# A change to a kernel

A Trainium2 kernel in Tile. Each change is traced through the code before it is run; then its result is given, and at the end why.

## The inputs

From the reference program:

~~~python
D_MODEL = 1024
BATCH = 1
SEQ = 256
DEPTH = 2
N_MIXERS = 4
F32 = jnp.float32
ROPE_THETA = 10000.0
DEEPNORM_ALPHA = (2.0 * DEPTH) ** 0.25
DEEPNORM_BETA = (8.0 * DEPTH) ** -0.25
LN_EPS = 1e-5
NEG_INF = -1e30
D_FF = ((8 * D_MODEL + 3 * 256 - 1) // (3 * 256)) * 256
RWKV_HEAD_DIM = 64
RWKV_HEADS = D_MODEL // RWKV_HEAD_DIM
RWKV_LORA_DECAY = 64
RWKV_LORA_ICLR = 64
RWKV_LORA_GATE = 128
RWKV_GN_EPS = 64e-5
GDN_HEAD_DIM = 128
GDN_HEADS = D_MODEL // GDN_HEAD_DIM
GDN_CONV = 4
GDN_CHUNK = 64
GDN_QKV = 3 * GDN_HEADS * GDN_HEAD_DIM
GDN_PROJ = 4 * GDN_HEADS * GDN_HEAD_DIM + 2 * GDN_HEADS
DIFF_HEADS = 8
DIFF_HEAD_DIM = D_MODEL // (2 * DIFF_HEADS)
ATTN_Q_BLOCK = 128
SWA_HEAD_DIM = 64
SWA_Q_HEADS = D_MODEL // SWA_HEAD_DIM
SWA_KV_HEADS = SWA_Q_HEADS // 8
SWA_WINDOW = 128
SWA_QKV = (SWA_Q_HEADS + 2 * SWA_KV_HEADS) * SWA_HEAD_DIM
N_META = 16
BLOCK = 128
SSD_HEADS = 8
SSD_HEAD_DIM = 64
SSD_D = SSD_HEADS * SSD_HEAD_DIM
SSD_GROUPS = 2
SSD_STATE = 64
def setup_inputs(seed=0):
    out = dict(first_inputs(seed))
    for name, value in second_inputs(seed + 1).items():
        if name != "x":
            out[name + "_2"] = value
    return out
def setup_inputs(seed=0):
    import zlib
    import numpy as np
    out = dict(_drawn_inputs(seed))
    spreads = {}
    factors = {'rwkv_w1': 8.0,
     'rwkv_w2': 8.0,
     'rwkv_a0': 5.752,
     'rwkv_k_k': 4.178,
     'rwkv_gn_g': 8.0,
     'rwkv_gn_b': 8.0,
     'gdn_norm_g': 8.0,
     'conv_b_2': 6.205,
     'd_skip_2': 8.0,
     'ssd_norm_g_2': 7.804,
     'fox_f_b_2': 27.984,
     'mla_q_norm_g_2': 8.0,
     'mla_kv_norm_g_2': 8.0}
    for name, (base, spread) in spreads.items():
        noise = np.random.default_rng([zlib.crc32(name.encode()), seed]).standard_normal(out[name].shape)
        drawn = base * np.exp(spread * noise) if base else spread * noise
        out[name] = jnp.asarray(drawn.astype(out[name].dtype))
    for name, factor in factors.items():
        out[name] = (out[name] * factor).astype(out[name].dtype)
    return out
~~~

## The kernel

This version passes the check below. Parts that the changes do not touch are left out, as marked.

~~~python
import math
from itertools import islice
from contextlib import ExitStack, contextmanager, nullcontext
import numpy as np
import concourse.bass as bass
import concourse.tile as tile
from concourse import mybir
from concourse.bass import ts
F32 = mybir.dt.float32
F32R = mybir.dt.float32r
AF = mybir.ActivationFunctionType
ALU = mybir.AluOpType
# ... lines 13 to 15 left out
NCH = 8
NFF = 22
# ... lines 18 to 20 left out
class Net:
# ... lines 22 to 67 left out
    def split(self, pool, name, src, T, tag=None):
        tag = tag or name
        h = pool.tile([128, T], F32R, name=name + "h", tag=tag + "h")
        l = pool.tile([128, T], F32R, name=name + "l", tag=tag + "l")
        self.split_to(h, l, src)
        return h, l
    def raw(self, name, g, n=1024, col=0):
        r = self.rawp.tile([128, n], F32, name="wr", padded_shape=[128, 1024])
        with self.tc.issue_after(self.first) if self.first is not None else nullcontext():
# ... lines 77 to 86 left out
    def wblock(self, name, g, kc=NCH):
        tiles = [self.weight(name, g * ((kc + 7) // 8) + i, min(8, kc - 8 * i) * 128) for i in range((kc + 7) // 8)]
        def f(k):
            h, l = tiles[k // 8]
            return h[:, ts(k % 8, 128)], l[:, ts(k % 8, 128)]
        return f
    def project(self, name, blocks, xs, T, per, cut=lambda g: 0):
        mm = self.nc.tensor.matmul
        nxt, late = self.wblock(name, blocks[0][0]), None
        for i, (g, done) in enumerate(blocks):
            w = nxt
            if i + 1 < len(blocks):
                nxt = self.wblock(name, blocks[i + 1][0])
            t0 = cut(g)
            o = self.ps("pj", T - t0)
            c = 0
            for k in range(NCH):
                wh, wl = w(k)
                for a, b in ((wh, xs[k][0]), (wh, xs[k][1]), (wl, xs[k][0])):
                    mm(o, a, b[:, t0:], start=(c == 0), stop=(c == 23))
                    c += 1
                    if c % per == 0 and c < 24:
                        if late:
                            late()
                            late = None
                        yield
            late = done(o)
            yield
        if late:
            late()
    def mm3(self, outs, ws, xs, kfirst=False, order=None):
        mm = self.nc.tensor.matmul
        K = len(xs)
        order = list(order if order is not None else range(K))
        if kfirst:
            for i, k in enumerate(order):
                for o, w in zip(outs, ws):
                    wh, wl = w(k)
                    mm(o, wh, xs[k][0], start=(i == 0), stop=False)
                    mm(o, wl, xs[k][0], start=False, stop=False)
            for o, w in zip(outs, ws):
                for i, k in enumerate(order):
                    mm(o, w(k)[0], xs[k][1], start=False, stop=(i == K - 1))
        else:
            for o, w in zip(outs, ws):
                for i, k in enumerate(order):
                    wh, wl = w(k)
                    mm(o, wh, xs[k][0], start=(i == 0), stop=False)
                    mm(o, wh, xs[k][1], start=False, stop=False)
                for i, k in enumerate(order):
                    mm(o, w(k)[1], xs[k][0], start=False, stop=(i == K - 1))
    def lnexp(self, after=None):
        with self.tc.issue_after(after.ins) if after is not None else nullcontext():
            self.nc.scalar.preload_act_table_set("natural_log_exp_and_others")
    def layer_norm(self, psums, xs, scale, eps, g, b, T, t_, split=None, front=None, slow=True, direct=0):
        nc, ap = self.nc, self.actp
        d = []
        mean = self.ps("S", T)
        msq = self.ps("S", T)
        q = [None] * NCH
        def squares(k):
            q[k] = t_("q")
            nc.scalar.activation(q[k], d[k], AF.Square)
            for i, (ps, a, t) in enumerate(((mean, sa, d), (msq, qa, q))):
                if i < direct:
                    nc.tensor.matmul(ps, self.ones1k, t[k], start=(k == 0), stop=(k == NCH - 1))
                elif 0 < k < NCH - 1:
                    nc.vector.tensor_tensor(a, t[0] if k == 1 else a, t[k], op=ADD)
# ... lines 155 to 160 stand in the diff
                nc.scalar.activation(m0, m0p, AF.Copy, scale=8.0)
                nc.vector.tensor_tensor(d[0], d[0], m0, op=SUB)
                for i in range(1, NCH if slow else 1):
                    nc.vector.tensor_tensor(xs[i], xs[i], m0, op=SUB)
                squares(0)
            r = ap.tile([128, T], F32, name=f"r{k}", padded_shape=[128, T2])
            nc.vector.scalar_tensor_tensor(r, ps, scale(k) if callable(scale) else scale, xs[k], op0=MUL, op1=ADD)
            d.append(r)
            if k:
                if not slow:
                    nc.vector.tensor_tensor(r, r, m0, op=SUB)
                squares(k)
        for ps, a, b_ in ((mean, sa, d[-1]), (msq, qa, q[-1]))[direct:]:
            nc.tensor.matmul(ps, self.ones1k, a, start=True, stop=False)
            nc.tensor.matmul(ps, self.ones1k, b_, start=False, stop=True)
        for _ in range(self.keep):
            nc.tensor.matmul(self.ps("pt", T), self.ones1k, d[-1], start=True, stop=True)
        m2, v, R = t_("m2"), t_("v"), t_("y")
        nc.scalar.activation(m2, mean, AF.Square)
        nc.vector.scalar_tensor_tensor(v, msq, eps, m2, op0=ADD, op1=SUB)
        nc.scalar.activation(v, v, AF.Ln)
        nc.scalar.activation(R, v, AF.Exp, scale=-0.5)
        sub = lambda k: nc.vector.tensor_tensor(d[k], d[k], mean, op=SUB)
        for k in range(4):
# ... lines 185 to 191 stand in the diff
                nc.vector.tensor_tensor(sp[k][1][:, :f], front[:, k], sp[k][0][:, :f].bitcast(F32), op=SUB)
        u = []
        for k in range(NCH):
            nc.vector.tensor_tensor(d[k], d[k], R, op=MUL)
            if k < 4:
                sub(k + 4)
            xn.append(ap.tile([128, f + T], F32, name=f"x{k}", padded_shape=[128, T2]))
            if split is not None:
                sp.append([ap.tile([128, f + T], F32R, name=f"s{k}{q}", padded_shape=[128, T2]) for q in "hl"])
                if f:
                    nc.scalar.copy(sp[k][0][:, :f], front[:, k])
                nc.scalar.activation(sp[k][0][:, f:], d[k], AF.Identity, scale=gs(k), bias=bs(k))
                u.append(t_("u") if split else xn[k][:, f:])
                nc.scalar.activation(u[k], d[k], AF.Identity, scale=gs(k), bias=bs(k))
                if k > 1:
                    parts(k - 2)
            else:
                nc.scalar.activation(xn[k], d[k], AF.Identity, scale=g(k), bias=b(k))
            if f:
                nc.gpsimd.tensor_copy(xn[k][:, :f], front[:, k])
        if split is not None:
# ... lines 213 to 220 stand in the diff
        with (self.psum(pj=5, S=2, pt=1) if own_psum else nullcontext()), self.tc.tile_pool(name="hid", bufs=1) as hp, self.tc.tile_pool(name="ft", bufs=2) as fp:
            hs = []
            def evac(gp, up, j):
                sg = fp.tile([128, T], F32, name="sg")
                self.last = nc.scalar.activation(sg, gp, AF.Silu)
                hh = fp.tile([128, T], F32, name="hh")
                nc.vector.tensor_tensor(hh, sg, up, op=MUL)
                hs.append(self.split(hp, f"h{j}", hh, T))
            for j in range(0, NFF, 2):
                ws = [self.wblock(wi, 2 * j + q) for q in range(4)]
                outs = [self.ps("pj", T) for _ in range(4)]
                self.mm3(outs, ws, sp, kfirst=(j == 0))
# ... lines 233 to 246 stand in the diff
        nc, cp, I = net.nc, net.cp, net.I
        self.mask = cst.tile([128, 3, T2], F32, name="amask")
        nc.sync.dma_start(self.mask, I["amask"])
        self.rope = cst.tile([128, 2, T2], F32, name="rope")
        nc.sync.dma_start(self.rope, I["rope"])
        self.tri = cst.tile([128, 128], F32, name="tri")
        nc.sync.dma_start(self.tri, I["tri"])
        self.ones = cst.tile([128, T2], F32, name="onest")
        nc.vector.memset(self.ones, 1.0)
        self.o256 = cst.tile([128, 128], F32, name="o256")
        nc.vector.memset(self.o256, 1.0 / 256)
        self.o128 = cst.tile([128, 128], F32, name="o128")
        nc.vector.memset(self.o128, 1.0 / 128)
        self.nid = cst.tile([64, 64], F32, name="nid")
        nc.vector.tensor_scalar(self.nid, net.ident[0:64, 0:64], -1.0, None, op0=MUL)
        self.identR = cst.tile([128, 128], F32R, name="identR")
        nc.scalar.copy(self.identR, net.ident)
    def rsq(self, y, ms, eps):
        nc = self.n.nc
        nc.scalar.activation(y, ms, AF.Ln, bias=self.n.consts[eps])
        nc.scalar.activation(y, y, AF.Exp, scale=-0.5)
        return y
    def mixer(self, l, xs, sp, f0):
        n, nc, P = self.n, self.n.nc, self.n.P
        T, TQ = T2, T2 - f0
        tc = self.n.tc
        with ExitStack() as es:
            es.enter_context(n.psum(pj=2, pt=1, yp=1, bc=1, S=2, sy=1))
            kp = es.enter_context(tc.tile_pool(name="mk", bufs=1))
            tp = es.enter_context(tc.tile_pool(name="mt", bufs=2))
            win = f"w_in{l}"
            kt = lambda name, w=T, dt=F32: kp.tile([128, w], dt, name=name)
            tt_ = lambda name, w=T, bufs=1: tp.tile([128, w], F32, name=name, bufs=bufs)
            pj = lambda: n.ps("pj", T)
            mm = nc.tensor.matmul
            outs = [n.ps(t, T) for t in ("pj", "pj", "yp", "bc")]
            n.mm3(outs, [n.wblock(win, i) for i in range(4)], sp, kfirst=True)
            pa, pckv, pB, pC = outs
            cum = kt("cum")
            cumh = kp.tile([64, T], F32R, name="cumh")
            cuml = kp.tile([64, T], F32R, name="cuml")
            tokq = kp.tile([128, 3, 8], F32, name="tokq")
            toks = kp.tile([128, 3, 72], F32, name="toks")
            K = kp.tile([128, 4, T], F32, name="mlaK")
            Q = kp.tile([128, 4, T], F32, name="mlaQ")
            def gates():
                mcol = kp.tile([64, 1], F32, name="mcol")
                nc.scalar.activation(mcol, P(f"alog{l}")[0:64], AF.Exp)
                nc.vector.tensor_scalar(mcol, mcol, -1.0, None, op0=MUL)
                z = tt_("spz")[0:64]
                nc.vector.tensor_scalar(z, pa[0:64], P(f"fab{l}")[0:64], P("sgn")[0:64], op0=ADD, op1=MUL)
                kr1 = tt_("kr1", bufs=2)
                kr2 = tt_("kr2", bufs=2)
                nc.vector.tensor_tensor(kr1[64:96], pa[64:96], self.rope[64:96, 0], op=MUL)
                nc.vector.tensor_tensor(kr2[64:96], pa[96:128], self.rope[96:128, 0], op=MUL)
                e = tt_("spe")[0:64]
                nc.scalar.activation(e, z, AF.Abs)
                nc.scalar.activation(e, e, AF.Exp, scale=-1.0)
                lw = tt_("kr1", bufs=2)[0:64]
                nc.scalar.activation(lw, e, AF.Ln, bias=1.0)
                nc.vector.tensor_tensor(K[64:96, 0], kr1[64:96], kr2[64:96], op=ADD)
                for h in range(1, 4):
                    nc.scalar.copy(K[64:96, h], K[64:96, 0])
                yield
                w1 = tt_("kr2", bufs=2)[0:64]
# ... lines 312 to 323 left out
                for i, (t0, tn) in enumerate(FQT[1:]):
# ... lines 325 to 328 left out
                for i, (t0, tn) in enumerate(STT):
# ... lines 330 to 339 left out
            def rms_in(chunks, ones, g, name, tags, out, w=T):
# ... lines 341 to 350 left out
                for i, q in enumerate(sq):
# ... lines 352 to 354 left out
                for i, r in enumerate(raws):
                    nc.vector.scalar_tensor_tensor(r, r, g(i), y, op0=MUL, op1=MUL)
                    out.append(n.split(kp, f"{name}{i}", r, w, tag=tags[i]))
# ... lines 358 to 381 left out
            def take_v(c):
                def done(o):
# ... lines 384 to 386 left out
                    for i, (t0, tn) in enumerate(FQT):
# ... lines 388 to 394 left out
            def heads():
# ... lines 396 to 403 left out
                for i, (t0, tn) in enumerate(FQT):
# ... lines 405 to 427 left out
            def states():
# ... lines 429 to 434 left out
                for g in range(2):
                    row = []
                    r = slice(64 * g, 64 * g + 64)
                    for i, (s0, sn) in enumerate(STT):
                        ps = n.ps("sy", T - s0)
                        mm(ps[:sn], Bn[r, s0:s0 + sn], Cn[r, s0:T], start=True, stop=True)
                        c = kp.tile([128, T - s0], F32, name=f"cb{g}_{i}")
# ... lines 442 to 449 left out
            def attend(c, q, k, v, fox):
# ... lines 451 to 453 left out
                def score(hh, i):
# ... lines 455 to 460 left out
                    S = n.ps("S", T)
# ... lines 462 to 479 left out
                    nc.scalar.activation(t[:qn, :kn], t[:qn, :kn], AF.Exp, scale=-1.0, bias=mn[:qn, 0:1], accum_out=mn[:qn, 1:2])
# ... lines 481 to 509 left out
                for u in range(len(units) + 2):
# ... lines 511 to 516 left out
                    if u == len(units) + 1:
                        key = (4 if fox else 6) + c
                        ys[key] = n.split(kp, f"yo{key}", yp[:, f0:], TQ)
# ... lines 520 to 536 left out
            def ssd():
                for i, (s0, sn) in enumerate(STT):
# ... lines 539 to 554 left out
                for c in range(4):
                    yp = n.ps("sy", T)
                    ysum[c] = kt(f"ys{c}")[:, :TQ]
                    for hh in range(2):
                        h = 2 * c + hh
                        bc = bcast(h)
                        for i, (s0, sn) in enumerate(STT):
# ... lines 562 to 579 left out
            def norms(gidx):
# ... lines 581 to 588 left out
                for e_ in range(2):
                    c = 2 * gidx + e_
                    nc.vector.scalar_tensor_tensor(ysum[c], ysum[c], P(f"ssdg{l}", c), y, op0=MUL, op1=MUL)
                    ys[c] = n.split(kp, f"yo{c}", ysum[c], TQ)
            def chain(*gens):
                for g in gens:
                    yield from g
            def when(ready, gen):
                while not ready():
                    yield
                yield from gen()
            have = set()
            def marked(i, done):
                def f(o):
                    done(o)
                    have.add(i)
                return f
            blocks = [(4, pcq.append), (5, pcq.append)] + [(12 + c, take_x(c)) for c in range(4)] + fox_blocks[0] + fox_blocks[1] + [(16 + c, take_z(c)) for c in range(4)]
            blocks = [(g, marked(g, done)) for g, done in blocks]
            run_spread((gates(), 6, 0, 0.142), (latents(), 7, 0, 0.15), (states(), 10, 0.088, 0.409), (when(lambda: len(cqn) > 1, heads), 9, 0.15, 0.3),
                       (n.project(win, blocks, sp, T, 8, lambda g: f0 if g in (4, 5, 6, 7) or g > 15 else 0), 384 // 8, 0, 1),
                       (chain(when(lambda: "q" in have, lambda: mla(0)), mla(1), when(lambda: 10 in have, lambda: fox(0)), when(lambda: 11 in have, lambda: fox(1))), 24 if f0 else 28, 0.307, 0.874),
                       (when(lambda: 15 in have and "s" in have, ssd), 33, 0.565, 0.919))
            order = [6, 7, 4, 0, 1, 5, 2, 3]
            xin = [ys[k] for k in range(8)]
            got, ahead = {}, []
            def out(k):
                if k not in got:
                    m = 4 if k == 0 else 2
                    outs = [n.ps(t, TQ) for t in ("pj", "pj", "yp", "bc")[:m]]
                    ws = ahead.pop() if ahead else [n.wblock(f"w_out{l}", k + i) for i in range(m)]
                    for a, b in ((0, 5), (5, 8)) if k == 0 else ((0, 8),):
                        for o, w in zip(outs, ws):
                            for i in range(a, b):
                                wh, wl = w(order[i])
                                h, lo = xin[order[i]]
                                mm(o, wh, h, start=(i == 0), stop=False)
                                mm(o, wh, lo, start=False, stop=False)
                                mm(o, wl, h, start=False, stop=(i == 7))
                    if k + m < NCH:
                        ahead.append([n.wblock(f"w_out{l}", k + m + i) for i in range(2)])
                    got.update({k + i: o for i, o in enumerate(outs)})
                return got[k]
            return n.layer_norm(out, [x[:, f0:] for x in xs], ISQ2, 0.5e-5, lambda k: P(f"ln2_g{l}", k), lambda k: P(f"ln2_b{l}", k), TQ,
                                lambda nm: tp.tile([128, TQ], F32, padded_shape=[128, T], name=nm, tag={"m0": "spz", "sa": "kr1", "qa": "kr2", "q": "rq", "m2": "spe", "v": "ckb", "y": "ckb"}[nm],
                                                   bufs=2 if nm not in ("m0", "m2") else 1), (), slow=False)
    def layer(self, l, xs, sp, last):
        n, P = self.n, self.n.P
        T = T2
        xs, sp = n.ffn(f"ffn1_in{l}", f"ffn1_out{l}", xs, sp, 0.5 * ISQ2, 0.5e-5,
                       lambda k: P(f"ln1_g{l}", k), lambda k: P(f"ln1_b{l}", k), T)
        f0 = META if last else 0
        xs, sp = self.mixer(l, xs, sp, f0)
        return n.ffn(f"ffn2_in{l}", f"ffn2_out{l}", xs, sp, 0.5 * ISQ2, 0.5e-5,
                     lambda k: P(f"ln3_g{l}", k), lambda k: P(f"ln3_b{l}", k), T - f0, None if last else ())
def run_together(*gens):
    live = [[g, n, 0] for g, n in gens if g is not None]
    while live:
        e = min(live, key=lambda e: (e[2] + 1) / e[1])
        try:
            next(e[0])
            e[2] += 1
        except StopIteration:
            live.remove(e)
def run_spread(*gens):
    live = [[g, n, a, b, 0] for g, n, a, b in gens]
    while live:
        e = min(live, key=lambda e: e[2] + (e[3] - e[2]) * (e[4] + 1) / e[1])
        try:
            next(e[0])
            e[4] += 1
        except StopIteration:
# ... lines 661 to 667 stand in the diff
    def mod_tile(self, l, part):
        m = self.mod[l, part] = self.modp.tile([128, 8], F32, name=f"mod{l}_{part}", bufs=1)
        return m
    def mod_out(self, l, part, g, pm):
        nc, m, c = self.n.nc, self.mod[l, part], slice(4 * g, 4 * g + 4)
        b = self.n.P(f"ada_b{l}", part * 8, 8)
        if part in (0, 3):
            nc.vector.tensor_tensor(m[:, c], pm, b[:, c], op=ADD)
        else:
            nc.vector.scalar_tensor_tensor(m[:, c], pm, 1.0, b[:, c], op0=ADD, op1=ADD)
            if part in (2, 5):
                nc.vector.tensor_scalar(m[:, c], m[:, c], ISQ2, None, op0=MUL)
    def adas(self, todo, pool, after=None, ring=None):
        n, nc = self.n, self.n.nc
        def out(l, part, g, acc):
            pm = n.ps("pt", 4)
            for j in range(4):
                nc.tensor.matmul(pm[:, j:j + 1], acc[:, ts(j, 128)], self.onecol, start=True, stop=True)
            self.mod_out(l, part, g, pm)
        held = None
        if callable(after):
            after = after()
        for l, part in todo:
            self.mod_tile(l, part)
            for g in range(2):
                acc = pool.tile([128, 512], F32, name="adacc", bufs=2)
                for q in range(4):
                    r = (ring or self.adap).tile([128, 1024], F32, name="adar")
                    with n.tc.issue_after(after) if after is not None else nullcontext():
                        nc.sync.dma_start(r, n.I[f"ada{l}"][part * 8 + g * 4 + q])
                    after = None
                    for k in range(2):
                        c = self.cond[:, 2 * q + k:2 * q + k + 1]
                        if q == k == 0:
                            nc.vector.tensor_scalar(acc, r[:, ts(k, 512)], c, None, op0=MUL)
                        else:
                            nc.vector.scalar_tensor_tensor(acc, r[:, ts(k, 512)], c, acc, op0=MUL, op1=ADD)
                    if q == 1 and held:
                        out(*held)
                    yield
                held = l, part, g, acc
        yield
        out(*held)
    def ada_start(self, pool, xs):
        n, nc = self.n, self.n.nc
        zero = pool.tile([128, 128], F32, name="zero0")
        nc.vector.memset(zero, 0.0)
        for part in range(2):
            self.mod_tile(0, part)
        loads = []
        for g in range(2):
            for part in range(2):
                for q in range(4):
                    r = pool.tile([128, 1024], F32, name=f"ada{g}{part}{q}")
                    self.last_load = nc.sync.dma_start(r, n.I["ada0"][part * 8 + g * 4 + q]).ins
                    loads.append(r)
            for k in range(4 * g, 4 * g + 4):
                with n.tc.issue_after(self.last_load):
                    self.last_load = nc.sync.dma_start(xs[k], n.I["x"][k]).ins
        held = None
        for g in range(2):
            for part in range(2):
                pm = n.ps("S" if part else "C", 4)
                nc.tensor.matmul(pm, zero, zero[:, 0:4], start=True, stop=False)
                acc = pool.tile([128, 512], F32, name="adacc0", bufs=2)
# ... lines 733 to 757 left out
    def affine(self, l, j):
        n, nc, P = self.n, self.n.nc, self.n.P
        m, q = (l, 3) if j == 0 else (l + 1, 0)
        sh, sc = self.mod[m, q], self.mod[m, q + 1]
        gs = self.modp.tile([128, 8], F32, name="ags", bufs=2)
        bs = self.modp.tile([128, 8], F32, name="abs", bufs=2)
        nc.vector.tensor_tensor(gs, sc, P(f"ln_g{l}{j}", 0, 8), op=MUL)
        nc.vector.tensor_tensor(bs, sc, P(f"ln_b{l}{j}", 0, 8), op=MUL)
        nc.vector.tensor_tensor(bs, bs, sh, op=ADD)
        return lambda k: gs[:, k:k + 1], lambda k: bs[:, k:k + 1]
    def ln(self, psums, xs, l, j, t_):
        n, P = self.n, self.n.P
        ga = self.mod[l, 2 + 3 * j]
        return n.layer_norm(psums, xs, lambda k: ga[:, k:k + 1], 0.5e-5, lambda k: P(f"ln_g{l}{j}", k),
                            lambda k: P(f"ln_b{l}{j}", k), T1, t_, self.affine(l, j), slow=False, direct=1)
# ... lines 773 to 814 left out
    def rwkv(self):
        n, nc, P, T = self.n, self.n.nc, self.n.P, T1
        tc = n.tc
        with ExitStack() as es:
# ... lines 819 to 827 left out
            def new_x(tag="x{}"):
                return [n.actp.tile([128, T], F32, name=f"x{k}", tag=tag.format(k), padded_shape=[128, T2]) for k in range(NCH)]
            st = [dict() for _ in range(NCH)]
# ... lines 831 to 833 left out
            with tc.tile_pool(name="adl", bufs=1) as adl:
                self.ada_start(adl, xs)
            tp = es.enter_context(tc.tile_pool(name="rt", bufs=1, reuse_waits="tile"))
# ... lines 837 to 841 left out
            def shifted(k):
                u = n.actp.tile([128, T + 1], F32, name=f"r{k}", padded_shape=[128, T2])
                nc.gpsimd.memset(u[:, 0:1], 0.0)
                nc.scalar.activation(u[:, 1:], xs[k], AF.Identity, scale=sc[:, k:k + 1], bias=sh[:, k:k + 1])
# ... lines 846 to 859 left out
            def lerps(i, name, out):
                if name == "M":
                    M = kp.tile([128, 2, NCH, T], F32R, name="Mset", tag="M")
                for k in range(NCH):
# ... lines 864 to 872 left out
            def lora(i, bank):
# ... lines 874 to 878 left out
                for k in range(NCH):
                    for a, b, m in ((0, 64, 3), (64, 128, 4)) if i == 0 else ((0, 128, 5),):
                        c = slice(128 * k + a, 128 * k + b)
                        nc.scalar.activation(mw[:, c], w[:, c], AF.Copy, scale=P("mu", m * 8 + k))
                for k in range(NCH):
# ... lines 884 to 893 left out
            def sigmoid(t, ps, nbias=0.0):
                nc.scalar.activation(t, ps, AF.Exp, scale=-1.0, bias=nbias)
                nc.vector.tensor_scalar(t, t, 1.0e18, 1.0, op0=MIN, op1=ADD)
                nc.scalar.activation(t, t, AF.Ln)
                nc.scalar.activation(t, t, AF.Exp, scale=-1.0)
# ... lines 899 to 902 left out
            yo = [None] * NCH
            KP = self.KAPPA
            H = [slice(0, 64), slice(64, 128)]
            def project(c, names="krv"):
                for nm in names:
# ... lines 908 to 910 left out
                    for k in range(NCH):
                        wh, wl = w(k)
                        with tc.issue_after(self.anchor) if self.anchor is not None and k % 2 < 0 else nullcontext():
                            for i, (a, b) in enumerate(((wh, L[k][0]), (wh, L[k][1]), (wl, L[k][0]))):
# ... lines 915 to 920 left out
            def stage_a(c):
# ... lines 922 to 926 left out
                for i, nm in enumerate(("SW", "AI")):
# ... lines 928 to 936 left out
                nc.scalar.activation(q, d["k"], AF.Square, scale=P("k_k", c))
# ... lines 938 to 940 left out
                nc.scalar.activation(rn, ps, AF.Ln, scale=64.0, bias=n.consts[1e-6])
                nc.scalar.activation(rn, rn, AF.Exp, scale=-0.5)
# ... lines 943 to 953 left out
                nc.scalar.activation(f, f, AF.Exp, scale=-KP)
# ... lines 955 to 960 left out
                nc.scalar.activation(E2, ds_, AF.Exp, scale=KP)
                nc.scalar.activation(E1, ds_, AF.Exp, scale=-KP)
                nc.scalar.activation(E0, dp, AF.Exp, scale=-KP)
# ... lines 964 to 1042 left out
            def stage_c(c):
                d = st[c]
                yp = n.ps("S", T)
                S = None
                for j in range(4):
                    cj = ts(j, 64)
                    if S is None:
# ... lines 1050 to 1056 left out
                    for r in H:
                        nc.tensor.matmul(yp[r, cj], d["vt"][r, cj], d["Rk"][r, cj], start=True, stop=False)
                        if S is not None:
                            nc.tensor.matmul(yp[r, cj], S[r], d["AR"][r, j, 1], start=False, stop=False)
                        anchor = nc.tensor.matmul(yp[r, cj], sa[r], d["Rb"][r, cj], start=False, stop=True).ins
                    if j < 3:
# ... lines 1063 to 1068 left out
                        if S is None:
# ... lines 1070 to 1074 left out
                        S = S2
# ... lines 1076 to 1085 left out
                nc.scalar.activation(q, ps, AF.Ln, bias=n.consts[64e-5])
                nc.scalar.activation(q, q, AF.Exp, scale=-0.5)
# ... lines 1088 to 1098 left out
            for g, m in ((gk, 4), (gr, 4)):
                for _ in range(m):
                    next(g)
# ... lines 1102 to 1105 left out
            for _ in range(1):
                next(first)
# ... lines 1108 to 1111 left out
            more = self.adas(self.PARTS[0], tp)
# ... lines 1113 to 1121 left out
            def tail():
                for _ in more:
                    yield
                have.add("more")
# ... lines 1126 to 1130 left out
            run_spread((tail(), 8 * len(self.PARTS[0]) + 1, om, om + lm),
                       *((after(lambda p=p: project(p), ("f", p), ("f", p - 1)), 24, p - 1 + of, p - 1 + of + lf) for p in range(1, NCH)),
                       *((after((lambda p=p: stage_a(p)) if p else (lambda: first), ("a", p), ("f", p)), 12, p + oa, p + oa + la) for p in range(NCH)),
                       *((after(lambda p=p: stage_b(p), ("b", p), ("a", p)), 12, p + ob, p + ob + lb) for p in range(NCH)),
                       *((after(lambda p=p: stage_c(p), ("c", p), ("b", p)), 6, p + oc, p + oc + lc) for p in range(NCH)),
                       (after(early, "e", "more", ("a", 7), ("c", 5)), 56, oe, oe + le))
            xs = new_x("s{}h")
            for k in range(NCH):
# ... lines 1139 to 1142 left out
    def ahead(self, wname, yo, banks, rest, zero):
        n, nc, T = self.n, self.n.nc, T1
        w, o = [], []
        def chunk(g, k):
# ... lines 1147 to 1149 left out
            for i, (a, b) in enumerate(((wh, yh), (wl, yh), (wh, yl))):
                nc.tensor.matmul(o[g], a, b, start=False, stop=(k == 7 and g % 2 == 1 and i == 2))
        def early():
            z = zero()
            nc.scalar.copy(z, n.zcol.to_broadcast([128, 512]))
            for g in range(NCH):
# ... lines 1156 to 1161 left out
                for k in range(6):
                    while yo[k] is None:
# ... lines 1164 to 1169 left out
            while yo[6] is None:
                yield
            for g in range(NCH):
# ... lines 1173 to 1236 left out
    def gdn(self, xs, sp):
        n, nc, P, T = self.n, self.n.nc, self.n.P, T1
        tc = n.tc
        with ExitStack() as es:
            es.enter_context(n.psum(pj=2, pt=1, G=1, C=1, B=2, S=1))
            kp = es.enter_context(tc.tile_pool(name="gk", bufs=1))
            tp = es.enter_context(tc.tile_pool(name="gt", bufs=1))
# ... lines 1244 to 1268 left out
            nc.scalar.activation(bg[0:32], ps[0:32], AF.Tanh, scale=0.5)
# ... lines 1270 to 1277 left out
            nc.scalar.activation(e[R], e[R], AF.Exp, scale=-1.0)
            nc.scalar.activation(lw[R], e[R], AF.Ln, bias=1.0)
# ... lines 1280 to 1295 left out
            st = [dict() for _ in range(4)]
# ... lines 1297 to 1311 left out
            def take_z(h):
                def done(o):
# ... lines 1314 to 1316 left out
                    last = nc.scalar.activation(zs[h], o, AF.Tanh, scale=0.5)
# ... lines 1318 to 1324 left out
            def stage_a(p):
# ... lines 1326 to 1354 left out
                for i in range(2):
# ... lines 1356 to 1366 left out
                    nc.scalar.activation(gl0[:, 1:2], gcol(0, h), AF.Exp, scale=-1.0, bias=gl0[:, 0:1])
# ... lines 1368 to 1373 left out
                    for J in range(2):
                        u = 2 * i + J
                        for a, dst in enumerate((N, PT)):
# ... lines 1377 to 1385 left out
                    nc.scalar.activation(kt[:, 0:128], ps[:, 0:128], AF.Copy, scale=gl0[:, 2:3])
                    nc.scalar.activation(kt[:, 128:256], ps[:, 128:256], AF.Copy, scale=egc[:, h:h + 1])
                    for J in range(2):
                        nc.scalar.activation(vt[:, ts(J, 128)], ps[:, ts(2 + J, 128)], AF.Copy, scale=q3[:, i, 2, J:J + 1])
# ... lines 1390 to 1392 left out
            def conv(ps, j, dst):
# ... lines 1394 to 1397 left out
                nc.scalar.activation(a, ps, AF.Copy, scale=cw[:, j * 4 + 3:j * 4 + 4])
# ... lines 1399 to 1408 left out
                X = d["X"] = XTF[p % 2]
                yield from self.inverse2(d["N"], 4, m1T, eye, mlo, X, tp)
                for i in range(2):
                    ps = n.ps("B", 384)
                    for J in range(2):
                        nc.tensor.matmul(ps[:, ts(J, 128)], X[:, 2 * i + J], d[f"vt{i}"][:, ts(J, 128)], start=True, stop=True)
                    nc.tensor.matmul(ps[:, 256:384], d[f"kt{i}"][:, 128:256], X[:, 2 * i + 1], start=True, stop=True)
                    o = d[f"U{i}"] = t_(f"U{i}", 2, 384)
                    nc.scalar.copy(o, ps)
                    if i:
                        have.add(("b", p))
                    yield
            def stage_c(p):
                while ("b", p) not in have:
                    yield
                d = st[p]
                for i in range(2):
                    h = 2 * p + i
                    U = d[f"U{i}"]
                    ps = n.ps("C", 128)
                    nc.tensor.matmul(ps, d[f"kt{i}"][:, 0:128], U[:, 0:128], start=True, stop=True)
                    S = t_(f"st{i}", 1, 128)
                    nc.scalar.copy(S, ps)
                    yield
                    ps = n.ps("C", 128)
                    nc.tensor.matmul(ps, U[:, 256:384], S, start=True, stop=True)
                    W1 = t_(f"w1{i}", 1, 128)
                    nc.vector.tensor_tensor(W1, U[:, 128:256], ps, op=SUB)
                    yield
                    po = n.ps("S", 384)
                    nc.tensor.matmul(po[:, 0:128], d["PT"][:, 2 * i], U[:, 0:128], start=True, stop=True)
                    nc.tensor.matmul(po[:, 128:256], d["KQ"][i][:, 1, 1], S, start=True, stop=True)
                    nc.tensor.matmul(po[:, 256:384], d["PT"][:, 2 * i + 1], W1, start=True, stop=True)
                    o = t_(f"o{i}")
                    rq = d["rq"]
                    nc.scalar.activation(o[:, 0:128], po[:, 0:128], AF.Copy, scale=rq[:, 2 * i:2 * i + 1])
                    t = t_(f"ot{i}", 1, 128)
                    nc.scalar.activation(t, po[:, 128:256], AF.Copy, scale=egc[:, h:h + 1])
                    nc.vector.tensor_tensor(t, t, po[:, 256:384], op=ADD)
                    nc.vector.tensor_scalar(o[:, 128:256], t, rq[:, 2 * i + 1:2 * i + 2], None, op0=MUL)
                    yield
                    ss = t_(f"oss{i}", 1, 4)
                    q = t_(f"oq{i}")
                    for J in range(2):
                        nc.scalar.activation(q[:, ts(J, 128)], o[:, ts(J, 128)], AF.Square, accum_out=ss[:, J:J + 1])
                    nc.vector.tensor_scalar(ss[:, 0:2], ss[:, 0:2], 1.0 / 128, 1e-6, op0=MUL, op1=ADD)
                    nc.gpsimd.tensor_tensor(ss[:, 2:4], ss[:, 0:2], pw[:, 2:4], op=ALU.pow)
                    for J in range(2):
                        nc.vector.tensor_scalar(o[:, ts(J, 128)], o[:, ts(J, 128)], ss[:, 2 + J:3 + J], None, op0=MUL)
                    yield
                    while h not in have:
                        yield
                    ps = n.ps("S", T)
                    for J in range(2):
                        nc.tensor.transpose(ps[:, ts(J, 128)], o[:, ts(J, 128)], n.ident)
                    nc.vector.scalar_tensor_tensor(zs[h], ps, P("gng"), zs[h], op0=MUL, op1=MUL)
                    yo[h] = n.split(kp, f"yo{h}", zs[h], T)
                    if i:
                        have.add(("c", p))
                    yield
            blocks = [((8, 0, 16)[a] + 2 * p + i, take(p, a, i)) for p in range(4) for a in range(3) for i in range(2)]
            late = [(24 + h, take_z(h)) for h in range(8)]
            for e, at in enumerate([16, 18, 20, 22, 28, 29, 30, 31]):
                blocks.insert(at, late[e])
            per = 6
# ... lines 1474 to 1481 stand in the diff
                while any(q not in have for q in keys):
                    yield
                yield from g()
            g0, g1, g2 = 0.167, 0.205, 0.1
            la, lb, lc = 0.054, 0.228, 0.172
            run_spread((n.project("gin", blocks, sp, T, per), 768 // per, 0, 1),
                       *((stage_a(p), 10, g0 + g1 * p, g0 + g1 * p + la) for p in range(4)),
                       *((stage_b(p), 15, g0 + g1 * p + la, g0 + g1 * p + la + lb) for p in range(4)),
                       *((stage_c(p), 10, g0 + g1 * p + la + lb, g0 + g1 * p + la + lb + lc) for p in range(4)),
                       (tail(), 8 * len(self.PARTS[2]) + 1, 0.062, 0.806),
                       (when(early, ("c", 2), "more"), 56, 1.114, 1.315))
            n_ps = n.ps
            n.ps = lambda tag, T=512: n_ps({"S": "B", "pt": "C"}.get(tag, tag), T)
            return self.ln(out, xs, 1, 0, lambda nm: tp.tile([128, T], F32, name=nm, tag={"m0": "o0", "sa": "o1", "qa": "oq0", "q": "za", "m2": "oq1", "v": "D0", "y": "D1", "u": "cva"}[nm], bufs=2 if nm in "qu" else 1))
    def ffn(self, l, xs, sp, front=None):
        n, nc, P = self.n, self.n.nc, self.n.P
        ga = lambda k: self.mod[l, 5][:, k:k + 1]
        with ExitStack() as es:
            es.enter_context(n.psum(pj=5, S=2, pt=1))
# ... lines 1501 to 1516 stand in the diff
        net = Net(ctx, tc, I, cols, T2)
        xs = []
        with tc.tile_pool(name="modp", bufs=1) as modp, tc.tile_pool(name="adap", bufs=2) as adap:
            front = modp.tile([128, NCH, META], F32, name="front")
            first = First(net)
            first.start(modp, adap)
            xs, sp = first.rwkv()
            nc.sync.dma_start(front, I["meta"])
            xs, sp = first.ffn(0, xs, sp)
            xs, sp = first.gdn(xs, sp)
            xs, sp = first.ffn(1, xs, sp, front)
        with tc.tile_pool(name="cst", bufs=1, reuse_waits="tile") as cst:
            second = Second(net, cst)
            for l in range(2):
                xs, sp = second.layer(l, xs, sp, l == 1)
            for k in range(NCH):
                nc.sync.dma_start(out[k], xs[k])
class Packer:
    def __init__(self):
        self.cols, self.parts, self.n = {}, [], 0
    def add(self, name, a):
        a = np.asarray(a)
        assert a.shape[0] == 128 and a.ndim == 2, (name, a.shape)
        self.cols[name] = self.n
        self.parts.append(a)
        self.n += a.shape[1]
    def vec(self, name, v):
        v = np.asarray(v).reshape(-1, 128)
        self.add(name, v.T)
def pack_w(W, groups, kc):
    W = np.asarray(W)
    Wz = np.concatenate([W, np.zeros((W.shape[0], 1), W.dtype)], 1)
    out = []
    for g in groups:
        g = np.asarray(g)
        g = np.where(g < 0, W.shape[1], g)
        b = Wz[:, g].reshape(kc, 128, len(g)).transpose(1, 0, 2)
        out.append(b.reshape(128, kc * len(g)))
    return np.ascontiguousarray(np.stack(out))
def pack_nat(W):
    W = np.asarray(W)
    kc, nb = W.shape[0] // 128, W.shape[1] // 128
    b = W.reshape(kc, 128, nb, 128).transpose(2, 1, 0, 3)
    b = np.ascontiguousarray(b).reshape(nb, 128, kc * 128)
    if kc <= 8:
        return b
    pieces = -(-kc // 8)
    b = np.concatenate([b, np.zeros((nb, 128, (pieces * 8 - kc) * 128), b.dtype)], 2)
    return np.ascontiguousarray(b.reshape(nb, 128, pieces, 1024).transpose(0, 2, 1, 3)).reshape(nb * pieces, 128, 1024)
def pack_ffn(gate, up, down):
    g, u = pack_nat(gate), pack_nat(up)
    return np.ascontiguousarray(np.stack([g, u], 1)).reshape(2 * NFF, 128, 1024), pack_nat(down)
def rng_(a, n):
    return list(range(a, a + n))
def pack_second(A, pk, inp):
    g = lambda name: np.asarray(inp[name + "_2"])
    zero = lambda n: [-1] * n
    Z, XBC, DT, FQ, FK, FV, FF, CQ, CKV, KR = 0, 512, 1280, 1288, 1544, 1800, 2056, 2060, 2316, 2444
    blkA = rng_(DT, 8) + zero(24) + rng_(FF, 4) + zero(28) + rng_(KR, 32) + rng_(KR + 16, 16) + rng_(KR, 16)
    order = sum([rng_(a, n) for a, n in ((CKV, 128), (XBC + 512, 256), (CQ, 256), (FQ, 256), (FK, 256), (FV, 256), (XBC, 512), (Z, 512))], blkA)
    groups = [order[128 * i:128 * i + 128] for i in range(20)]
    uq = sum([rng_(96 * h, 96) + rng_(96 * h + 80, 16) + rng_(96 * h + 64, 16) for h in range(4)], [])
    ukv = sum([rng_(128 * h, 64) for h in range(4)], []) + sum([rng_(128 * h + 64, 64) for h in range(4)], [])
    for l in range(2):
        for f in ("ffn1", "ffn2"):
# ... lines 1582 to 1604 left out
    for i, (q0, qn) in enumerate(FQT):
# ... lines 1606 to 1613 left out
    for i, s in enumerate((1.0, -(96.0 ** -0.5))):
# ... lines 1615 to 1617 left out
def pack_first(A, pk, inp):
# ... lines 1619 to 1632 left out
    for i, nm in enumerate(("rr", "rk", "rv")):
# ... lines 1634 to 1667 left out
def kernel(**inputs):
# ... lines 1669 to 1676 left out
    A["x"] = np.asarray(inputs["x"])[0].T.reshape(NCH, 128, T1)
    A["meta"] = np.asarray(inputs["meta_2"]).T.reshape(NCH, 128, META).transpose(1, 0, 2)
# ... lines 1679 to 1684 left out
    out = nc.dram_tensor("out_0_dram", (NCH, 128, T1), F32, kind="ExternalOutput").ap()
# ... lines 1686 to 1690 left out
~~~

## The check

Each version is built for the chip and then run in the instruction-level simulator with its race detector on. The run must end, and the outputs must be finite and agree with the reference within bounds. A version can fail by a data race, a semaphore race, a deadlock, NaN or inf, wrong values, a read of memory that it has not written, or a refusal by the build. The simulator fills memory that was never written with NaN and refuses most reads of bytes that still belong to an earlier tile. Tile gives a tile its slot at its first write; tiles of one tag take their slots in the order in which the code first writes them, while other ready work may be reordered; a deadlock over slots is found when the kernel is built.

## Change 1, to the kernel above

~~~diff
--- before.py
+++ after.py
@@ -155,6 +155,8 @@
         sa, qa, m0 = t_("sa"), t_("qa"), t_("m0")
         for k in range(NCH):
             ps = psums(k)
+            if k == NCH - 2:
+                gain = split() if callable(split) else split
             if k == 1:
                 m0p = self.ps("pt", T)
                 nc.tensor.matmul(m0p, self.ones1k, d[0], start=True, stop=True)
@@ -185,7 +187,7 @@
             sub(k)
         xn, sp = [], []
         f = META if front is not None else 0
-        gs, bs = split or (g, b)
+        gs, bs = gain or (g, b)
         def parts(k):
             nc.vector.tensor_tensor(sp[k][1][:, f:], u[k], sp[k][0][:, f:].bitcast(F32), op=SUB)
             if f:
@@ -213,8 +215,12 @@
             for k in range(NCH - 2, NCH):
                 parts(k)
         if split:
-            for k in range(NCH):
-                nc.scalar.activation(xn[k], d[k], AF.Identity, scale=g(k), bias=b(k))
+            def residual():
+                for k in range(NCH):
+                    nc.scalar.activation(xn[k], d[k], AF.Identity, scale=g(k), bias=b(k))
+                    if k % 2:
+                        yield
+            self.residual = residual()
         return xn, sp
     def ffn(self, wi, wo, xs, sp, scale, eps, g, b, T, split=(), hook=None, own_psum=True, front=None):
         nc = self.nc
@@ -233,14 +239,16 @@
                 for q in range(2):
                     evac(outs[2 * q], outs[2 * q + 1], j + q)
                 if hook:
-                    hook(j)
+                    hook(0, j // 2)
             self.lnexp(self.last)
             def down(n):
                 o = self.ps("pj", T)
                 self.mm3([o], [self.wblock(wo, n, NFF)], hs)
+                if hook:
+                    hook(1, n)
                 return o
             return self.layer_norm(down, xs, scale, eps, g, b, T, lambda nm: fp.tile([128, T], F32, name=nm, bufs=2 if nm in "qu" else 1),
-                                   split(hp) if callable(split) else split, front)
+                                   split, front)
 class Second:
     def __init__(self, net, cst):
         self.n = net
@@ -661,7 +669,8 @@
             live.remove(e)
 class First:
     KAPPA = math.exp(-0.5)
-    PARTS = [[(0, 2), (0, 3), (0, 4)], [(0, 5), (1, 0), (1, 1), (1, 2), (1, 3)], [(1, 4)], [(1, 5)]]
+    PARTS = [[(0, 2), (0, 3), (0, 4)], [(0, 5), (1, 0), (1, 1), (1, 2)], [(1, 3), (1, 4)], [(1, 5)]]
+    HOOKS = [[0, 0, 2, 2, 3, 3, 3, 3, 3, 3, 3], [2, 1, 1, 1, 1, 1, 1]], [[0, 0, 1, 1, 1, 1, 1, 1, 1, 1, 1], [0, 0]]
     def __init__(self, net):
         self.n = net
         self.anchor = None
@@ -1474,8 +1483,11 @@
             early, out = self.ahead("gd_out", yo, ("G", "pt", "pj", "pj"), lambda g, q: n.actp.tile([128, T], F32R, name=f"s{g}{q}", padded_shape=[128, T2]),
                                     lambda: tp.tile([128, 512], F32R, name="zero", tag="kq0", bufs=2))
             more = self.adas(self.PARTS[2], tp, lambda: n.last_raw)
+            residual = n.residual
             def tail():
-                for _ in more:
+                for i, _ in enumerate(more):
+                    if i > 1:
+                        next(residual, None)
                     yield
                 have.add("more")
             def when(g, *keys):
@@ -1501,16 +1513,19 @@
             accp = es.enter_context(n.tc.tile_pool(name="adp", bufs=1))
             ring = es.enter_context(n.tc.tile_pool(name="adap2", bufs=4))
             more = self.adas(self.PARTS[1 + 2 * l], accp, lambda: n.last_raw, ring)
-            per = -(-(8 * len(self.PARTS[1 + 2 * l]) + 1) // 9)
-            def hook(j):
-                for _ in range(0 if j < 4 else per):
+            residual = n.residual
+            def hook(down, j):
+                steps = self.HOOKS[l][down]
+                if not down and j > 1:
+                    next(residual, None)
+                for _ in range(steps[j] if j < len(steps) else 0):
                     next(more, None)
-                if j == NFF - 2:
+                if j == len(steps) - 1 and down:
                     for _ in more:
                         pass
             return n.ffn(f"ffn_in{l}", f"ffn_out{l}", xs, sp, ga, 0.5e-5,
                          lambda k: P(f"ln_g{l}1", k), lambda k: P(f"ln_b{l}1", k), T1,
-                         (lambda _: self.affine(l, 1)) if front is None else (), hook=hook, own_psum=False, front=front)
+                         (lambda: self.affine(l, 1)) if front is None else (), hook=hook, own_psum=False, front=front)
 def network(tc, I, out, cols):
     nc = tc.nc
     with ExitStack() as ctx:
~~~

### Trace

1. The hunks in order.
 - `layer_norm`: `gain` is computed at `k == NCH - 2`, after `psums(k)`. A callable `split` is resolved there.
 - `gs, bs = gain or (g, b)`.
 - The writes of `xn[k]` (tag `x{k}`) from `d[k]` (tag `r{k}`) become a generator `self.residual`, two tiles per `next`.
 - `Net.ffn`: `hook(0, j // 2)` in the up loop, a new `hook(1, n)` inside `down`, and `split` passed through uncalled.
 - `PARTS`: (1,3) moves from list 1 to list 2. `HOOKS` is a new table.
 - `gdn.tail` advances the residual from i = 2.
 - `First.ffn`: the new hook advances the residual and the ada steps, and the `affine` lambda loses its argument.

2. Is `gain` always bound? The loop runs k = 0..7, so k = 6 is always reached. The cases for `split` are as follows.
 - A tuple from `self.affine(l, j)` gives itself.
 - `()` and `None` give a falsy value, so `(g, b)` is used.
 - A lambda is called with no argument, which matches `lambda: self.affine(l, 1)`.
 The tests `if split` and `t_("u") if split` see a truthy lambda where they formerly saw a truthy tuple. This closes.

3. Which residuals exist? `if split:` holds for rwkv's `ln`, for ffn 0 and for gdn's `ln`. The second ffn has `front` set, so `split=()` and `xn` is written at once through `u.append(... xn[k][:, f:])`. In `Second` every `split` is `()` or `None`, so nothing is left pending there.

4. Does each residual finish before `xs` is read? The generator yields after k = 1, 3, 5 and 7, so four `next` calls write all eight tiles.
 - ffn: up-loop indices are 0..10 (j = 0, 2, .., 20). `not down and j > 1` gives nine calls at 2..10, and all eight tiles are written by index 5. The first read of `xs` is in `layer_norm`, after the loop.
 - gdn: two parts give 8*2 + 1 = 17 yields, so i = 0..16 and `next(residual, None)` runs fifteen times from i = 2. All eight tiles are written by i = 5. `run_spread` returns only when every generator has ended, and `self.ln(out, xs, ...)` follows it.
 No unwritten `x{k}` is read.

5. Can `d[k]` be overwritten first? `d[k]` is an `actp` tile of tag `r{k}`, a pool that outlives the stages. In an ffn the printed code writes `r{k}` next in that ffn's own `layer_norm`, after up index 5. In gdn the printed writer is again `layer_norm` at the end. Parts of gdn are left out (lines 1244 to 1268 and others), and whether they use tag `r{k}` cannot be read. The content of `d[k]` is final after the multiply by `R`, and the later activations only read it. `mean` and `R` are not needed by the residual.

6. Does the `x{k}` slot order hold? The tile is made in `layer_norm` but takes its slot at its first write, in the residual. The previous `x{k}` holder was last read in the preceding `layer_norm` or earlier, and the next `x{k}` is written in the following one at the earliest. First writes therefore keep code order and no later tile of the tag precedes a pending one. The scale and bias are `g(k)` and `b(k)`, the packed constants, not the rotating `ags`/`abs` tiles, so `bufs=2` there is not strained.

7. Are ScalarE's tables a concern when Identity falls between Silu or Tanh calls? The Trainium skill page "ScalarE: Activation LUTs" says that cheap filler functions such as identity stand in every set, and that the compiler puts a needed load before an activation. The values stay right.

8. ada steps for ffn 0. PARTS[1] has four parts: 32 loop yields plus one, then `out(*held)` on call 34. HOOKS[0][0] sums to 2+2+7*3 = 25. Part (0,5) g = 0 is output on call 6 and g = 1 on call 10, both in the up loop, so `scale(0)` reads written columns. Down indices 0..6 add 2+1*6 = 8, giving 33. At j = 6, `len(steps) - 1` is 6 and `down` is 1, so the rest is drained, including call 34. `psums(6)` returns after that, and only then is `split()` called. It reads mod[1,0] and mod[1,1], both complete. At j = 7 the bound test gives 0 steps.

9. ada steps for ffn 1. PARTS[3] is one part, with 9 yields and the last `out` on call 10. HOOKS[1][0] gives nine calls. The g = 0 half, columns 0..3, is output on call 6. Is the g = 1 half late for `scale`? `hook(1, 0)` does nothing, and `hook(1, 1)` drains call 10 and writes columns 4..7. `scale(0)` reads column 0, already written, and `scale(4)` comes three iterations after the drain. The split across the drain is safe because `ga` indexes one column: `self.mod[l, 5][:, k:k + 1]`.

10. gdn's needs: `ga = self.mod[1, 2]` comes from PARTS[1]. `affine(1, 0)` reads mod[1,3] and mod[1,4], both now in PARTS[2] and drained by `tail`, which sets "more" only after the final `out`. `early` still waits on "more" before taking the `pt` bank. rwkv's (0,2), (0,3) and (0,4) are unchanged.

11. PSUM in the down phase: `pm` uses `pt` with one buffer. At k = 1, `hook(1, 1)` runs inside `psums(1)`, so `pm` is written and read by `mod_out` before `m0p` takes the slot. `m0p` is read by the Copy activation before the next `pm`. `mean` and `msq` hold the two `S` slots, and `down` rotates `pj` among five. No hold crosses a request, so no slot cycle appears.

12. DMA and SBUF: `adar` loads during the down phase use the ring of 4, and each is consumed by the two VectorE steps issued right after it. `accp` and `ring` are entered in `es`, which is still open while `n.ffn` runs. No tile is added and no operand reaches a new memory: the residual is ScalarE SBUF to SBUF.

13. The riskiest new access is the deferred ScalarE read of `d[k]` with its write of `xn[k]` inside gdn. It closes on `if i > 1: next(residual, None)` over 17 yields and on the printed next writer of `r{k}` being the closing `layer_norm`. The residue is the unprinted gdn lines and scheduling of the longer-lived `r{k}` slots. The forecast is that the version passes.

Verdict before the run: it passes the check (chance of passing: 87 in 100).

### Result

The version passed the check.

## Why change 1 passed

A near version read memory that it had not written, or went out of bounds:

~~~text
RuntimeError: Attempt to read data for sbuf tensor mod1_1_6278 (id: 1098) accessed memory that's partially uninitialized
~~~

From that version to this one:

~~~diff
--- before.py
+++ after.py
@@ -156,4 +156,6 @@
         for k in range(NCH):
             ps = psums(k)
+            if k == NCH - 2:
+                gain = split() if callable(split) else split
             if k == 1:
                 m0p = self.ps("pt", T)
@@ -186,5 +188,5 @@
         xn, sp = [], []
         f = META if front is not None else 0
-        gs, bs = split or (g, b)
+        gs, bs = gain or (g, b)
         def parts(k):
             nc.vector.tensor_tensor(sp[k][1][:, f:], u[k], sp[k][0][:, f:].bitcast(F32), op=SUB)
@@ -247,5 +249,5 @@
                 return o
             return self.layer_norm(down, xs, scale, eps, g, b, T, lambda nm: fp.tile([128, T], F32, name=nm, bufs=2 if nm in "qu" else 1),
-                                   split(hp) if callable(split) else split, front)
+                                   split, front)
 class Second:
     def __init__(self, net, cst):
@@ -1524,5 +1526,5 @@
             return n.ffn(f"ffn_in{l}", f"ffn_out{l}", xs, sp, ga, 0.5e-5,
                          lambda k: P(f"ln_g{l}1", k), lambda k: P(f"ln_b{l}1", k), T1,
-                         (lambda _: self.affine(l, 1)) if front is None else (), hook=hook, own_psum=False, front=front)
+                         (lambda: self.affine(l, 1)) if front is None else (), hook=hook, own_psum=False, front=front)
 def network(tc, I, out, cols):
     nc = tc.nc
~~~

The rule is from the simulator's message: a VectorE instruction such as those in `affine` may not read tile bytes that no instruction has yet written. The change moves ada work of the first `ffn` into its down phase, so the place that could break is the moment `self.affine(l, 1)` reads `self.mod[1, 0]` and `self.mod[1, 1]`.

A tile's second half is written four `next` calls after its first. For (1, 1) these are calls 22 and 26. The up loop makes 0+0+2+2+7*3 = 25 calls, so only columns 0 to 3 of mod1_1 exist when it ends. Call 26 comes in `hook(1, 0)`, inside `psums(0)`.

The near version evaluated `split(hp) if callable(split) else split` as an argument of `layer_norm`, before any `down` ran. `affine` then read all eight columns of `sc`, which fits the message: mod1_1 "partially uninitialized". Here the lambda goes through uncalled, and `gain = split() if callable(split) else split` stands after `ps = psums(k)` at k = 6. By then `hook(1, 6)` has drained `more`. The passing kernel before the change made all its ada calls in the up loop, which protected the early call.

On a chip. No chip run of this version is shown, and a pass in the simulator leaves that open.

The trace in hindsight. The forecast was right, and step 8 decided it: 25 calls in the up loop, 8 in the down phase, then a drain before `split()`. Step 13 named the deferred read of `d[k]` as the riskiest access, while the near run failed at the place that step 8 closed. Step 5 left open whether the unprinted gdn lines use tag `r{k}`, and step 13 left open the longer-held `r{k}` slots. The pass shows that neither broke this build in the simulator; it does not tell whether the unprinted lines use the tag.

To carry over. When work that fills a tile is spread into a later phase, count the generator calls up to the line that evaluates the reader's arguments, half-tile by half-tile, and check that a deferred callable is called only after the calls that write the columns it reads.
